# A change to a kernel

A Trainium2 kernel in raw Bass. Each change is traced through the code before it is run; then its result is given, and at the end why.

## The inputs

From the reference program:

~~~python
D_MODEL = 1024
BATCH = 1
SEQ = 256
DEPTH = 2
ATT_HEADS = 8
ATT_HEAD_DIM = 64
ATT_WIDTH = ATT_HEADS * ATT_HEAD_DIM
MOBA_BLOCK = 256
MOBA_TOPK = 3
MOBA_Q_CHUNK = 32
RET_HEADS = 4
RET_HEAD_DIM = 128
RET_WIDTH = RET_HEADS * RET_HEAD_DIM
RET_CHUNK = 128
ROPE_BASE = 10000.0
IN_PROJ_WIDTH = 3 * ATT_WIDTH + 4 * RET_WIDTH
D_FF = 2816
N_EXPERTS = 8
TOP_K = 2
EXPERT_D_FF = 2816
MOE_GROUP = 128
EPS = 1e-6
HEAD_DIM = 64
BLOCK_Q = 128
ROPE_THETA = 10000.0
GRID_W = 64
N_EVEN = (DEPTH + 1) // 2
N_ODD = DEPTH // 2
GMLP_GROUPS = 8
GMLP_GROUP_DIM = 64
GMLP_CHUNK = 128
GMLP_WIDTH = GMLP_GROUPS * GMLP_GROUP_DIM
DIFF_HEADS = 4
DIFF_D = 64
DIFF_V = 2 * DIFF_D
MLA_HEADS = 8
MLA_Q_RANK = 256
MLA_KV_RANK = 128
MLA_NOPE = 64
MLA_ROPE = 32
MLA_V = 64
GQA_Q_HEADS = 8
GQA_KV_HEADS = 2
GQA_GROUP = GQA_Q_HEADS // GQA_KV_HEADS
GQA_DIM = 64
EVEN_IN = 2 * GMLP_WIDTH + 2 * DIFF_HEADS * 2 * DIFF_D + DIFF_HEADS * DIFF_V
EVEN_OUT = GMLP_WIDTH + DIFF_HEADS * DIFF_V
def setup_inputs(seed=0):
    out = dict(first_inputs(seed))
    for name, value in second_inputs(seed + 1).items():
        if name != "x":
            out[name + "_2"] = value
    return out
def setup_inputs(seed=0):
    import zlib
    import numpy as np
    out = dict(_drawn_inputs(seed))
    spreads = {}
    factors = {'ret_out_g': 3.069,
     'ffn1_norm_2': 5.212,
     'ffn2_norm_2': 6.627,
     'ev_norm_2': 3.275,
     'ev_sgu_norm_2': 8.0,
     'ev_b_s_2': 7.55,
     'ev_q_norm_2': 8.0,
     'ev_k_norm_2': 8.0,
     'ev_lam_q1_2': 57.346,
     'ev_lam_k1_2': 56.753,
     'ev_lam_q2_2': 8.0,
     'ev_lam_k2_2': 5.119,
     'ev_sub_norm_2': 23.388,
     'od_norm_2': 8.0,
     'od_cq_norm_2': 8.0,
     'od_ckv_norm_2': 8.0,
     'od_mla_q_norm_2': 8.0,
     'od_mla_k_norm_2': 8.0,
     'od_gqa_q_norm_2': 8.0,
     'od_gqa_k_norm_2': 8.0}
    for name, (base, spread) in spreads.items():
        noise = np.random.default_rng([zlib.crc32(name.encode()), seed]).standard_normal(out[name].shape)
        drawn = base * np.exp(spread * noise) if base else spread * noise
        out[name] = __import__('jax').numpy.asarray(drawn.astype(out[name].dtype))
    for name, factor in factors.items():
        out[name] = (out[name] * factor).astype(out[name].dtype)
    return out
~~~

## The kernel

This version passes the check below. Parts that the changes do not touch are left out, as marked.

~~~python
import numpy as np
import concourse.bass as bass
import concourse.mybir as mybir
from concourse.alu_op_type import AluOpType as ALU
F32 = mybir.dt.float32
F32R = mybir.dt.float32r
BF16 = mybir.dt.bfloat16
U32 = mybir.dt.uint32
ACTF = mybir.ActivationFunctionType
AX = mybir.AxisListType
ds = bass.ds
P = 128
S = 256
NT = S // P
D = 1024
KD = D // P
FF = 2816
STEP_F = 256
STEPS = FF // STEP_F
NE = 8
SLAB = 512
RAW, SPL = 12, 6
# ... lines 23 to 37 stand in the diff
    def need(self, *marks):
        for sem, value in marks:
            if self.seen.get(sem.name, 0) < value:
                self.q.wait_ge(sem, value)
                self.seen[sem.name] = value
    def did(self, ins):
        ins.then_inc(self.sem, 1)
        self.count += 1
        return (self.sem, self.count)
    def run(self, marks, op, *args, **kw):
        self.need(*marks)
        return self.did(op(*args, **kw))
def program(nc, io, out, upto=13):
    sp, act, pe, dve = nc.sync, nc.scalar, nc.tensor, nc.vector
    SP, ACT, PE, DVE = (Engine(nc, q, n) for q, n in
                        ((sp, "sp_count"), (act, "act_count"), (pe, "pe_count"), (dve, "dve_count")))
    compute = (mybir.EngineType.Activation, mybir.EngineType.PE, mybir.EngineType.DVE)
    def sb(name, shape, dt=F32):
        return nc.alloc_sbuf_tensor(name, shape, dt)
    def over(name, shape, base, skip=0, dt=F32):
        return nc.alloc_sbuf_tensor_at(name, shape, dt, offset=base + skip)
    def sem(name):
        return nc.alloc_semaphore(name)
    raw = [sb(f"raw{i}", [P, 1024]) for i in range(RAW)]
    hi = [sb(f"hi{i}", [P, 1024], F32R) for i in range(SPL)]
    lo = [sb(f"lo{i}", [P, 1024], F32R) for i in range(SPL)]
    x = sb("x_res", [P, NT, D])
    gates = sb("gates", [P, 2, D])
    at_gates = nc.sbuf_base - 8192
    xn = sb("xn", [P, NT, D])
    at_xn = nc.sbuf_base - 8192
    aT = [sb("aT_hi", [P, KD, S], F32R), sb("aT_lo", [P, KD, S], F32R)]
    at = nc.sbuf_base
    proj = sb("proj", [P, NT, 3584])
    at_proj = at
    at = nc.sbuf_base
    qkT = sb("qkT", [P, 16, S])
    at_qkT = at
    at = nc.sbuf_base
    probs = sb("probs", [P, 2, NT * S])
    at_probs = at
    probsT = sb("probsT", [P, 2, NT * S])
    tables = sb("tables_sb", [P, sum(TABLES.values())])
    cols = sb("cols_sb", [P, P])
    rows = sb("rows", [P, sum(n for _, n in ROWS)])
    small = sb("small", [P, 256])
    gain_cols = sb("gain_cols", [P, 16])
    mod_cols = sb("mod_cols", [P, 32])
    zeros = sb("zeros", [1, SLAB], BF16)
    ones = sb("ones", [1, P])
    mod_rows = over("mod_rows", [P, 6 * D], at_proj)
    cs_wide = over("cs_wide", [P, KD, P], at_proj, 24 * 1024)
    silu_g = over("silu_g", [P, NT, STEP_F], at_proj)
    hid = over("hid", [P, NT, STEP_F], at_proj, 2048)
    hidT = [over("hidT_hi", [P, 2 * S], at_proj, 4096, F32R), over("hidT_lo", [P, 2 * S], at_proj, 6144, F32R)]
    cT = [over("cT_hi", [P, KD, P], at_qkT, 0, F32R), over("cT_lo", [P, KD, P], at_qkT, 4096, F32R)]
    vec_rows = over("vec_rows", [P, P], at_proj)
    bias_row = over("bias_row", [1, 2 * D], at_qkT, 8192)
    bias_ss2 = over("bias_ss2", [1, 2 * D], at_probs)
    rope_tmp = over("rope_tmp", [P, 2048], at_probs)
    k_full = over("k_full", [P, NT, 768], at_gates)
    probs_d = over("probs_d", [P, 4, NT * S], at_gates)
# ... lines 100 to 105 stand in the diff
    hT_full = over("hT_full", [P, KD, S], at_qkT)
    w_s = over("w_s", [P, 8, P], at_probs)
    w_sT = over("w_sT", [P, 8, P], at_probs, 4096)
    final_g = over("final_g", [P, D], at_probs)
    psum = [nc.alloc_psum_tensor(f"bank{i}", [P, 512], F32) for i in range(8)]
    col_at, n = {}, 0
    for name, k in COLUMNS:
        col_at[name] = n
        n += k
    n_cols = n
    row_at, n = {}, 0
# ... lines 117 to 123 left out
    def table(name):
        return tables[:, tab_at[name]:tab_at[name] + TABLES[name]]
    def col(name, k):
        return cols[:, col_at[name] + k:col_at[name] + k + 1]
    def row(name):
        return rows[:, row_at[name]:row_at[name] + dict(ROWS)[name]]
    ident = table("ident")
# ... lines 131 to 137 left out
    raw_full = [sem(f"raw_full{i}") for i in range(RAW)]
    hi_done, lo_done, unit_free = sem("hi_done"), sem("lo_done"), sem("unit_free")
    stage_units = [48, 36, FFN_UNITS, 48, 36, NE * FFN_UNITS, 0, FFN_UNITS, 28, FFN_UNITS, FFN_UNITS, 23, FFN_UNITS]
    total = sum(stage_units[:upto])
    st = {"load": 0, "split": 0, "use": 0, "lap": 0, "sp_lap": 0}
    def load(*parts):
        u, lap = st["load"], st["sp_lap"]
        st["load"] += 1
        slot = u % RAW
        if u >= RAW:
            sp.wait_ge(lo_done, u - RAW + 1 + 12 * lap)
        for dst, src in parts:
            sp.dma_start(dst(raw[slot]), src).then_inc(raw_full[slot], 32 // len(parts))
    def split_one():
        u, lap = st["split"], st["lap"]
        st["split"] += 1
        act.wait_ge(raw_full[u % RAW], 32 * (u // RAW + 1) + 32 * lap)
        if u >= SPL:
            act.wait_ge(unit_free, u - SPL + 1 + 12 * lap)
        act.activation(hi[u % SPL][:, :], raw[u % RAW][:, :], ACTF.Copy).then_inc(hi_done, 1)
        dve.wait_ge(hi_done, u + 1 + 12 * lap)
        dve.tensor_tensor(lo[u % SPL][:, :], raw[u % RAW][:, :], hi[u % SPL][:, :].bitcast(F32),
                          ALU.subtract).then_inc(lo_done, 1)
# ... lines 161 to 163 left out
    def unit(u, k=2, width=512):
        return [s[u % SPL][:, 0:k * width].rearrange("p (k n) -> p k n", k=k) for s in (hi, lo)]
    def passes(bank, left, right, first, last):
        for n, (a, b) in enumerate(((0, 0), (0, 1), (1, 0))):
            ins = pe.matmul(bank, left[a], right[b], start=first and n == 0, stop=last and n == 2)
        return ins
    def proj_load(w, c0, width, kd=KD):
        v = w[:, c0:c0 + width].rearrange("(k p) n -> p k n", p=P)
        for k in range(0, kd, 2):
            load((lambda r: r[:, :].rearrange("p (k n) -> p k n", k=2)[:, :, 0:width], v[:, k:k + 2, :]))
    bank_mark = [()] * 8
    def slab(width, evacuate, marks=(), kd=KD):
        u = st["use"]
        n_units = kd // 2
        split_to(u + n_units)
        for t in range(NT):
            PE.need(*bank_mark[t])
            for j in range(n_units):
                if t == 0:
                    pe.wait_ge(lo_done, u + j + 1)
                w = unit(u + j)
                for kk in range(2):
                    k = 2 * j + kk
                    if t == 0 and marks:
                        PE.need(marks[k])
                    ins = passes(psum[t][:, 0:width], [a[:, k, t * P:(t + 1) * P] for a in aT],
                                 [r[:, kk, 0:width] for r in w], k == 0, k == kd - 1)
                if t == NT - 1:
                    ins.then_inc(unit_free, 1)
            if t == 0:
                mark0 = PE.did(ins)
                bank_mark[0] = evacuate(0, psum[0][:, 0:width], mark0)
# ... lines 196 to 207 stand in the diff
            w = unit(u + j)
            for kk in range(2):
                k = 2 * j + kk
                if marks:
                    PE.need(marks[k])
                ins = passes(psum[t][:, :], [a[:, k, t * P:(t + 1) * P] for a in aT],
                             [r[:, kk, :] for r in w], k == 0, k == KD - 1)
# ... lines 215 to 257 stand in the diff
            for t in range(NT):
                for half in range(2):
                    ins = passes(psum[4 + 2 * t + half][:, :],
                                 [a[:, f * S + t * P:f * S + (t + 1) * P] for a in hidT],
                                 [r[:, half * SLAB:(half + 1) * SLAB] for r in w], False,
                                 last and f == 1)
            ins.then_inc(unit_free, 1)
    def ffn_load(gate, up, down):
        def gu(c):
            for k in range(UNITS_GU):
                load((lambda r: r[:, :].rearrange("p (k n) -> p k n", k=2)[:, :, 0:STEP_F], gate(c, 2 * k)),
                     (lambda r: r[:, :].rearrange("p (k n) -> p k n", k=2)[:, :, STEP_F:], up(c, 2 * k)))
        def dn(c):
            for f in range(2):
                load((lambda r: r[:, :], down(c, f)))
        gu(0)
        base, lap = st["load"], st["sp_lap"]
        with sp.Fori(0, (STEPS - 1) // 2) as i:
            st["sp_lap"] = lap + i
            for b in range(2):
                gu(2 * i + b + 1)
# ... lines 279 to 300 stand in the diff
            look_ahead(UNITS_D)
            pe_turn(g - 1, lap)
            hidT_split(u, g - 1, lap)
            pe_gate_up(1, u, g, lap)
            silu_mul(0, None, g, lap, weight)
            look_ahead(UNITS_GU)
            pe_down(u + UNITS_GU, g - 1, lap)
        def round_of(g, u, lap):
            for b in range(2):
                step(g + b, u + b * (UNITS_GU + UNITS_D), lap)
        pe_gate_up(0, u0, g0, lap, marks)
        silu_mul(0, None, g0, lap, weight)
        pe_gate_up(1, u0, g0, lap)
        look_ahead(UNITS_GU)
        g, u, split = g0 + 1, u0 + UNITS_GU, st["split"]
        with nc.Fori(0, looped, engines=compute) as i:
            st["lap"] = lap + i
            round_of(g, u, lap + i)
        st["lap"], st["split"] = lap, split + RAW * looped
        g, u = g + 2 * looped, u + RAW * looped
        if final:
            round_of(g, u, lap)
            g, u = g + 2, u + RAW
# ... lines 324 to 326 left out
        look_ahead(UNITS_D)
        pe_down(u, g - 1, lap)
        ffn["g"], st["use"] = g, u + UNITS_D
    x_mark = []
    mod_marks = []
    def fetch(name, *copies):
        landed = sem(name)
        ACT.need(*x_mark)
        for dst, src in copies:
            act.dma_start(dst, src).then_inc(landed, 16)
        return (landed, 16 * len(copies))
    def flat(name):
        v = io[name]
        return v.rearrange({1: "a -> a", 2: "a b -> (a b)", 3: "a b c -> (a b c)"}[len(v.shape)])
    start = fetch("small_in",
                  (tables[:, :], io["tables"]), (x[:, :, :], io["x"][0].rearrange("(t p) d -> p t d", p=P)),
                  *((vec_rows[col_at[n]:col_at[n] + k, :], flat(n).rearrange("(k p) -> k p", p=P)) for n, k in COLUMNS),
# ... lines 344 to 349 stand in the diff
    cols_in = DVE.run([m], dve.tensor_copy, cols[:, 0:n_cols], psum[3][:, 0:n_cols])
    bank_mark[3] = (cols_in,)
    x_mark[:] = [start]
    def rstd_of(ss, n, width, marks):
        v, r = tiny(width), tiny(width)
        a = DVE.run(marks, dve.tensor_scalar, v, ss, 1.0 / n, EPS, ALU.mult, ALU.add)
        b = ACT.run([a], act.activation, v, v, ACTF.Sqrt)
        return r, DVE.run([b], dve.reciprocal, r, v)
    def turn_to_aT(src, nk, marks, gain, bias=None, full=None, free=()):
        PE.need(*marks)
        for b in range(4, 8):
            PE.need(*bank_mark[b])
        done = []
        for k0 in range(0, nk, 2):
            b = 4 + k0 // 2
            ks = range(k0, min(k0 + 2, nk))
            bank = {k: psum[b][:, (k - k0) * S:(k - k0 + 1) * S] for k in ks}
            for k in ks:
                for t in range(NT):
                    ins = pe.transpose(bank[k][:, t * P:(t + 1) * P], src(t, k), ident)
            m = PE.did(ins)
            if bias is None:
                for k in ks:
                    h = ACT.run([m, *free], act.activation, aT[0][:, k, :], bank[k], ACTF.Identity, scale=gain(k))
                for k in ks:
                    done.append(DVE.run([h], dve.scalar_tensor_tensor, out=aT[1][:, k, :], in0=bank[k],
                                        scalar=gain(k), in1=aT[0][:, k, :].bitcast(F32), op0=ALU.mult,
                                        op1=ALU.subtract))
                bank_mark[b] = (done[-1],)
# ... lines 379 to 388 left out
    def normed(gain, bias=None, free=()):
# ... lines 390 to 392 left out
        r, m = rstd_of(ss, D, NT, sq)
        for t in range(NT):
            m = DVE.run([m], dve.tensor_scalar, xn[:, t, :], x[:, t, :], r[:, t:t + 1], None, ALU.mult)
        return turn_to_aT(lambda t, k: xn[:, t, k * P:(k + 1) * P], KD, [m], gain, bias,
                          hT_full if bias else None)
    def gated_add(t, half, bank, mark, gate=None, factor=1.0):
        xs = x[:, t, half * SLAB:(half + 1) * SLAB]
        if gate is None:
            x_mark[0] = DVE.run([mark, x_mark[0]], dve.scalar_tensor_tensor, out=xs, in0=bank,
                                scalar=factor, in1=xs, op0=ALU.mult, op1=ALU.add)
        else:
            tmp = xn[:, t, half * SLAB:(half + 1) * SLAB]
            a = DVE.run([mark], dve.tensor_tensor, tmp, bank,
                        gates[:, gate, half * SLAB:(half + 1) * SLAB], ALU.mult)
            x_mark[0] = DVE.run([a, x_mark[0]], dve.tensor_tensor, xs, xs, tmp, ALU.add)
        return (x_mark[0],)
    def add_ffn(mark, gate=None, factor=1.0):
        for t in range(NT):
            for half in range(2):
                b = 4 + 2 * t + half
                bank_mark[b] = gated_add(t, half, psum[b][:, :], mark, gate, factor)
        for b in range(3):
            bank_mark[b] = bank_mark[7]
    def dense_ffn(gate, up, down, marks, g=None, factor=1.0):
        final = st["use"] + FFN_UNITS == total
        ffn_load(gate, up, down)
        zero_y([m for b in range(4, 8) for m in bank_mark[b]])
# ... lines 420 to 426 stand in the diff
        return w[ds(c * STEP_F + f * P, P), :]
    mod_done = sem("mod_done")
    def conditioning(layer):
        w = io["ada_w"][layer]
        def load_round(c):
            for s in range(3):
                v = w[:, ds((3 * c + s) * SLAB, SLAB)].rearrange("(k p) n -> p k n", p=P)
                for k in range(0, KD, 2):
                    load((lambda r: r[:, :].rearrange("p (k n) -> p k n", k=2), v[:, k:k + 2, :]))
        n_rounds = 6 * D // SLAB // 3
        load_round(0)
        base, sp_lap = st["load"], st["sp_lap"]
        with sp.Fori(0, n_rounds - 1) as i:
            st["sp_lap"] = sp_lap + i
            load_round(i + 1)
        st["load"], st["sp_lap"] = base + 12 * (n_rounds - 1), sp_lap
        c8 = cols[:, col_at["c"]:col_at["c"] + KD]
        cs = tiny(KD)
        a = ACT.run([cols_in, x_mark[0]], act.activation, cs, c8, ACTF.Silu)
        a = DVE.run([a], dve.tensor_copy, cs_wide[:, :, :], cs.unsqueeze(2).to_broadcast([P, KD, P]))
        h = ACT.run([a, *bank_mark[0], *bank_mark[1]], act.activation, cT[0][:, :, :], cs_wide[:, :, :], ACTF.Copy)
        left_mark = DVE.run([h], dve.tensor_tensor, cT[1][:, :, :], cs_wide[:, :, :],
                            cT[0][:, :, :].bitcast(F32), ALU.subtract)
        ACT.need(x_mark[0])
        b_row = fetch(f"bias_in{layer}", *((dst[:, :], io["ada_b"][layer:layer + 1, D * c0:D * c1]) for dst, c0, c1 in
                      ((bias_row, 0, 2), (bias_g1, 2, 3), (bias_ss2, 3, 5), (bias_g2, 5, 6))))
        PE.need(left_mark)
        m0 = layer * 12
        def round_of(c, n, u, lap):
            for s in range(3):
                bank = psum[s]
# ... lines 458 to 460 left out
                for j in range(4):
                    pe.wait_ge(lo_done, u + 4 * s + j + 1 + 12 * lap)
# ... lines 463 to 467 left out
                    ins.then_inc(unit_free, 1)
                for _ in range(4):
                    split_one()
                act.wait_ge(unit_free, u + 4 * s + 4 + 12 * lap)
                act.activation(mod_rows[:, ds((3 * c + s) * SLAB, SLAB)], bank[:, :], ACTF.Copy).then_inc(mod_done, 1)
# ... lines 473 to 477 left out
        split = st["split"]
# ... lines 479 to 493 left out
        bank_mark[3] = (cm,)
        for b in range(4, 8):
            PE.need(*bank_mark[b])
        for g in range(2):
            for half in range(2):
                bank = psum[4 + 2 * g + half]
# ... lines 500 to 521 left out
    out_sem = sem("out_stored")
    def project(w, width, marks, kd=KD, at=0, func=None):
# ... lines 524 to 539 left out
    def project_out(w, marks, gate=None):
        for half in range(2):
# ... lines 542 to 544 left out
    def turn_heads(src, n, width, marks, at=0):
# ... lines 546 to 573 left out
    def group_norm(view, n, d, marks, gains=()):
# ... lines 575 to 585 left out
    def attention(n, width, q, k, v, scale, dst, marks, causal=False, pair=None):
# ... lines 587 to 590 left out
        turned_of, pv_of, ready = {}, {}, {}
        def scores(h):
# ... lines 593 to 622 left out
            if maps == 2:
                i = (h * 2) % len(bufs)
                w = []
                for t in range(NT):
                    j0, j1 = (t * 2) * n + h, (t * 2 + 1) * n + h
# ... lines 628 to 635 left out
        def turn(h):
            b = 2 + h % 2
            e = bufs[(h * maps) % len(bufs)]
            PE.need(*ready[h], *bank_mark[b])
            for kc in range(NT):
                for t in range(NT):
                    ins = pe.transpose(psum[b][:, kc * S + t * P:kc * S + (t + 1) * P],
                                       e[:, t * S + kc * P:t * S + (kc + 1) * P], ident)
            m = PE.did(ins)
            turned_of[h] = (m,)
            old = pv_of.get(h - 2, ())
            if causal:
                m = ACT.run([m, *old], act.activation, probsT[:, h % 2, :], psum[b][:, :], ACTF.Copy)
            else:
                m = DVE.run([m, *old], dve.tensor_copy, probsT[:, h % 2, :], psum[b][:, :])
            bank_mark[b] = (m,)
        def values(h):
            PE.need(*bank_mark[2 + h % 2])
            if h == 0:
                PE.need(*bank_mark[6], *bank_mark[7])
            for t in range(NT):
                last = t if causal else NT - 1
                for kc in range(last + 1):
                    ins = pe.matmul(psum[6 + t][:, h * width:(h + 1) * width],
                                    probsT[:, h % 2, kc * S + t * P:kc * S + (t + 1) * P], v(h, kc),
                                    start=kc == 0, stop=kc == last)
            pv_of[h] = (PE.did(ins),)
# ... lines 663 to 699 left out
        marks = normed(lambda k: gain_cols[:, k:k + 1], lambda k: mod_cols[:, k:k + 1], mod_marks)
# ... lines 701 to 749 left out
        marks = turn_to_aT(lambda t, k: xn[:, t, k * P:(k + 1) * P], KD, [*o_a, *o_r],
                           lambda k: col("att_out_g", 4 * layer + k) if k < 4 else col("ret_out_g", 4 * layer + k - 4))
        project_out(io["w_out"][layer], marks, gate=0)
    def even_mixer():
        marks = normed(lambda k: col("ev_norm_2", k))
# ... lines 755 to 786 left out
        bank_mark[2] = bank_mark[3] = (ga[-1],)
# ... lines 788 to 804 left out
        marks = turn_to_aT(lambda t, k: xn[:, t, k * P:(k + 1) * P], KD, [*ga, *o_b, sm],
                           lambda k: 1.0 if k < 4 else sub)
        project_out(io["ev_w_out_2"][0], marks)
    def odd_mixer():
        marks = normed(lambda k: col("od_norm_2", k))
# ... lines 810 to 818 left out
        for i, (c0, n) in enumerate(((CQ, 256), (CKV, 128))):
# ... lines 820 to 823 left out
        marks = turn_to_aT(lambda t, k: xn[:, t, k * P:(k + 1) * P], 3, cn,
                           lambda k: col("od_cq_norm_2", k) if k < 2 else col("od_ckv_norm_2", 0))
# ... lines 826 to 830 left out
        pe.wait_ge(lo_done, u + 1)
        kvm = []
        for i in range(4):
            half, t = i // 2, i % 2
# ... lines 835 to 840 left out
            else:
                ins.then_inc(unit_free, 1)
# ... lines 843 to 849 left out
        m2 = [*out_marks, *kvm]
# ... lines 851 to 885 left out
        marks = turn_to_aT(lambda t, k: xn[:, t, k * P:(k + 1) * P], KD, [*o_c, *o_d], lambda k: 1.0)
# ... lines 887 to 891 left out
    def route():
        rm = fetch("router_in", (router[:, :, :], io["router_w"][0].rearrange("(k p) e -> p k e", p=P)))
        marks = normed(lambda k: gain_cols[:, 8 + k:9 + k], lambda k: mod_cols[:, 16 + k:17 + k])
        PE.need(rm, *marks, *bank_mark[3])
        for t in range(NT):
            for k in range(KD):
                ins = pe.matmul(psum[3][:, t * NE:(t + 1) * NE], hT_full[:, k, t * P:(t + 1) * P],
                                router[:, k, :], start=k == 0, stop=k == KD - 1)
        m = PE.did(ins)
        for t in range(NT):
            lg, top, idx = tiny(NE), tiny(NE), tiny(NE)
            a = DVE.run([m], dve.tensor_copy, lg, psum[3][:, t * NE:(t + 1) * NE])
            b = DVE.run([a], dve.max, top, lg)
            iu = top_idx[:, :]
            b = DVE.run([b], dve.max_index, iu, top, lg)
            b = DVE.run([b], dve.tensor_copy, idx, iu)
            e, r = tiny(2), tiny(2)
            a = DVE.run([b], dve.tensor_tensor, e[:, 0:1], top[:, 1:2], top[:, 0:1], ALU.subtract)
            a = ACT.run([a], act.activation, e[:, 0:1], e[:, 0:1], ACTF.Exp)
            a = DVE.run([a], dve.tensor_scalar, e[:, 1:2], e[:, 0:1], 1.0, None, ALU.add)
            a = DVE.run([a], dve.reciprocal, r[:, 0:1], e[:, 1:2])
            a = DVE.run([a], dve.tensor_tensor, r[:, 1:2], r[:, 0:1], e[:, 0:1], ALU.mult)
            w = [tiny(NE), tiny(NE)]
            for i in range(2):
                a = DVE.run([a, b], dve.tensor_scalar, w[i], table("iota8"), idx[:, i:i + 1], r[:, i:i + 1],
# ... lines 917 to 923 stand in the diff
        base, sp_lap = st["load"], st["sp_lap"]
        with sp.Fori(0, NE // 2) as q:
            st["sp_lap"] = sp_lap + pair_rounds * q
            for z in range(2):
                ffn_load(*(lambda c, k, w=w: w[ds(q, 1), z, k * P:(k + 2) * P, ds(c * STEP_F, STEP_F)]
# ... lines 929 to 945 stand in the diff
        sq = [ACT.run([x_mark[0]], act.activation, xn[:, t, :], x[:, t, :], ACTF.Square,
                      accum_out=ss[:, t:t + 1]) for t in range(NT)]
        r, m = rstd_of(ss, D, NT, sq)
        for t in range(NT):
            x_mark[0] = DVE.run([m, fm], dve.scalar_tensor_tensor, out=x[:, t, :], in0=x[:, t, :],
                                scalar=r[:, t:t + 1], in1=final_g[:, :], op0=ALU.mult, op1=ALU.mult)
    def ffn_2(name, layer):
        marks = normed(lambda k: col(f"{name}_norm_2", 8 * layer + k))
        gu, dn = io[f"{name}_w_gu_2"][layer], io[f"{name}_w_down_2"][layer]
        dense_ffn(lambda c, k: cols_of(gu, c, k), lambda c, k: cols_of(gu, c, k, FF),
                  lambda c, f: rows_of(dn, c, f), marks, factor=0.5)
    def block_1_ffn():
        marks = normed(lambda k: gain_cols[:, 8 + k:9 + k], lambda k: mod_cols[:, 16 + k:17 + k])
# ... lines 959 to 966 left out
    assert st["use"] == st["load"] == st["split"] == total, (st, total)
    store_x()
def tables_of_shapes():
    f = np.float32
    pos = np.arange(S)
    out = {"ident": np.eye(P, dtype=f)}
    causal = np.where(pos[None, :] <= pos[:, None], 0.0, -1e30).astype(f)
    out["causal"] = causal.reshape(NT, P, S).transpose(1, 0, 2)
    gamma = np.log(1.0 - 2.0 ** (-5.0 - np.arange(4, dtype=np.float64)))
    diff = pos[None, :] - np.arange(P)[:, None]
    out["decay"] = (np.where(diff >= 0, np.exp(np.maximum(diff, 0)[None] * gamma[:, None, None]), 0.0)
                    * P ** -0.5).astype(f).transpose(1, 0, 2)
    def angles(p, dim):
        inv = f(10000.0) ** (-np.arange(dim // 2, dtype=f) / f(dim // 2))
        ang = p.astype(f)[:, None] * inv.astype(f)[None, :]
        return [g(ang).astype(f).reshape(NT, P, dim // 2).transpose(1, 0, 2) for g in (np.cos, np.sin)]
    for name, dim in (("ret", 128), ("diff", 64), ("mla", 32)):
        out[name + "_cos"], out[name + "_sin"] = angles(pos, dim)
    row_angle, col_angle = angles(pos // 64, 32), angles(pos % 64, 32)
# ... lines 986 to 991 stand in the diff
    from concourse.bass_utils import run_bass_kernel_spmd
    nc = bacc.Bacc("TRN2", target_bir_lowering=False, num_devices=1)
    arrays = {name: np.ascontiguousarray(a) for name, a in inputs.items()}
    arrays["tables"] = tables_of_shapes()
    io = {name: nc.dram_tensor(name, a.shape, mybir.dt.from_np(a.dtype), kind="ExternalInput").ap()
          for name, a in arrays.items()}
    out = nc.dram_tensor("out", (1, S, D), F32, kind="ExternalOutput").ap()
    program(nc, io, out)
    result = run_bass_kernel_spmd(nc, [arrays], core_ids=[0])
    return result.results[0]["out"]
~~~

## The check

Each version is built for the chip and then run in the instruction-level simulator with its race detector on. The run must end, and the outputs must be finite and agree with the reference within bounds. A version can fail by a data race, a semaphore race, a deadlock, NaN or inf, wrong values, a read of memory that it has not written, or a refusal by the build. The simulator fills memory that was never written with NaN and refuses most reads of bytes that still belong to an earlier tile.

## Change 1, to the kernel above

~~~diff
--- before.py
+++ after.py
@@ -23,15 +23,30 @@
 UNITS_GU, UNITS_D = 4, 2
 FFN_UNITS = STEPS * (UNITS_GU + UNITS_D)
 EPS = 1e-6
+SLOTS = P
 TABLES = {"ident": P, "causal": NT * S, "decay": 4 * S, "ret_cos": NT * 64, "ret_sin": NT * 64,
           "diff_cos": NT * 32, "diff_sin": NT * 32, "mla_cos": NT * 16, "mla_sin": NT * 16,
-          "gqa_cos": NT * 32, "gqa_sin": NT * 32, "iota8": NE}
+          "gqa_cos": NT * 32, "gqa_sin": NT * 32, "iota8": NE,
+          "iota": P, "before": P}
 COLUMNS = [("norm_mix_g", 16), ("norm_ffn_g", 16), ("ffn1_norm_2", 16), ("ffn2_norm_2", 16),
            ("ev_norm_2", 8), ("od_norm_2", 8), ("c", 8), ("att_out_g", 8), ("ret_out_g", 8),
            ("ev_b_s_2", 8), ("ev_sub_norm_2", 1), ("od_cq_norm_2", 2), ("od_ckv_norm_2", 1)]
 ROWS = [("ev_q_norm_2", 64), ("ev_k_norm_2", 64), ("ev_sgu_norm_2", 512), ("od_mla_q_norm_2", 96),
         ("od_mla_k_norm_2", 96), ("od_gqa_q_norm_2", 64), ("od_gqa_k_norm_2", 64),
         ("ev_lam_q1_2", 64), ("ev_lam_k1_2", 64), ("ev_lam_q2_2", 64), ("ev_lam_k2_2", 64)]
+class Rounds:
+    def __init__(self, nc, queue, name, per_round):
+        self.q, self.sem, self.per_round, self.count, self.round = queue, nc.alloc_semaphore(name), per_round, 0, 0
+    def need(self, *marks):
+        for sem, value in marks:
+            self.q.wait_ge(sem, value)
+    def run(self, marks, op, *args, **kw):
+        self.need(*marks)
+        return self.did(op(*args, **kw))
+    def did(self, ins):
+        ins.then_inc(self.sem, 1)
+        self.count += 1
+        return (self.sem, self.count + self.per_round * self.round)
 class Engine:
     def __init__(self, nc, queue, name):
         self.q, self.sem, self.count, self.seen = queue, nc.alloc_semaphore(name), 0, {}
@@ -100,6 +115,19 @@
     gq_pairs = over("gq_pairs", [P, NT, 4, P], at_gates)
     expert_w = sb("expert_w", [P, 2 * NE])
     top_idx = sb("top_idx", [P, 8], U32)
+    xn_split = [over("xn_hi", [P, NT, D], at_proj, 8192, F32R), over("xn_lo", [P, NT, D], at_proj, 16384, F32R)]
+    onehot = over("onehot", [P, 2, NT, P], at_proj, 24576, F32R)
+    onehotT = over("onehotT", [P, 2 * NT * P], at_proj, 26624, F32R)
+    x_full = over("x_full", [P, KD, P], at_probs, 4096)
+    ysum = over("ysum", [P, NT, D], at_qkT)
+    y_split = [over("y_hi", [P, D], at_qkT, 8192, F32R), over("y_lo", [P, D], at_qkT, 12288, F32R)]
+    ones_sq = sb("ones_sq", [P, P])
+    picked = sb("picked", [P, 2 * NE])
+    slot_of = sb("slot_of", [P, 2 * NE])
+    busiest = sb("busiest", [P, 1])
+    busiest_i = sb("busiest_i", [P, 1], mybir.dt.int32)
+    pair_w = sb("pair_w", [P, 2 * NT])
+    slot_w = sb("slot_w", [P, 2])
     bias_g1 = over("bias_g1", [1, D], at_xn + 8192)
     bias_g2 = over("bias_g2", [1, D], at_xn)
     router = over("router_sb", [P, KD, NE], at_probs)
@@ -196,12 +224,15 @@
                 st["use"] += n_units
                 split_to(u + n_units + 4)
         bank_mark[1] = evacuate(1, psum[1][:, 0:width], (unit_free, u + n_units))
-    gu_done, silu_done, hid_done = sem("gu_done"), sem("silu_done"), sem("hid_done")
-    turned, hidT_hi_done, hidT_lo_done = sem("turned"), sem("hidT_hi_done"), sem("hidT_lo_done")
-    ffn = {"g": 0}
+    class Events:
+        def __init__(self, name):
+            self.gu, self.silu, self.hid = sem(name + "_gu"), sem(name + "_silu"), sem(name + "_hid")
+            self.turned, self.hi, self.lo = sem(name + "_turned"), sem(name + "_hidT_hi"), sem(name + "_hidT_lo")
+    ev_dense, ev_all, ev_slots = Events("dense"), Events("all_tokens"), Events("slots")
+    ffn = {"g": 0, "ev": ev_dense}
     def pe_gate_up(t, u, g, lap, marks=()):
         if g > 0:
-            pe.wait_ge(hid_done, 2 * (g - 1) + t + 1 + 4 * lap)
+            pe.wait_ge(ffn["ev"].hid, 2 * (g - 1) + t + 1 + 4 * lap)
         for j in range(UNITS_GU):
             if t == 0:
                 pe.wait_ge(lo_done, u + j + 1 + 12 * lap)
@@ -215,43 +246,43 @@
             if t == 1:
                 ins.then_inc(unit_free, 1)
         if t == 0:
-            ins.then_inc(gu_done, 1)
+            ins.then_inc(ffn["ev"].gu, 1)
     def silu_mul(t, u_end, g, lap, weight):
         if t == 0:
-            act.wait_ge(gu_done, g + 1 + 2 * lap)
+            act.wait_ge(ffn["ev"].gu, g + 1 + 2 * lap)
         else:
             act.wait_ge(unit_free, u_end + 12 * lap)
         if g > 0:
-            act.wait_ge(hid_done, 2 * (g - 1) + t + 1 + 4 * lap)
-        act.activation(silu_g[:, t, :], psum[t][:, 0:STEP_F], ACTF.Silu).then_inc(silu_done, 1)
-        dve.wait_ge(silu_done, 2 * g + t + 1 + 4 * lap)
+            act.wait_ge(ffn["ev"].hid, 2 * (g - 1) + t + 1 + 4 * lap)
+        act.activation(silu_g[:, t, :], psum[t][:, 0:STEP_F], ACTF.Silu).then_inc(ffn["ev"].silu, 1)
+        dve.wait_ge(ffn["ev"].silu, 2 * g + t + 1 + 4 * lap)
         if g > 0:
-            dve.wait_ge(turned, g + 2 * lap)
+            dve.wait_ge(ffn["ev"].turned, g + 2 * lap)
         up = psum[t][:, STEP_F:2 * STEP_F]
         if weight is None:
             ins = dve.tensor_tensor(hid[:, t, :], silu_g[:, t, :], up, ALU.mult)
         else:
             ins = dve.scalar_tensor_tensor(out=hid[:, t, :], in0=silu_g[:, t, :], scalar=weight(t),
                                            in1=up, op0=ALU.mult, op1=ALU.mult)
-        ins.then_inc(hid_done, 1)
+        ins.then_inc(ffn["ev"].hid, 1)
     def pe_turn(g, lap):
-        pe.wait_ge(hid_done, 2 * g + 2 + 4 * lap)
+        pe.wait_ge(ffn["ev"].hid, 2 * g + 2 + 4 * lap)
         if g > 0:
-            pe.wait_ge(hidT_lo_done, g + 2 * lap)
+            pe.wait_ge(ffn["ev"].lo, g + 2 * lap)
         for f in range(2):
             for t in range(NT):
                 ins = pe.transpose(psum[2][:, f * S + t * P:f * S + (t + 1) * P],
                                    hid[:, t, f * P:(f + 1) * P], ident)
-        ins.then_inc(turned, 1)
+        ins.then_inc(ffn["ev"].turned, 1)
     def hidT_split(u_before, g, lap):
-        act.wait_ge(turned, g + 1 + 2 * lap)
+        act.wait_ge(ffn["ev"].turned, g + 1 + 2 * lap)
         act.wait_ge(unit_free, u_before + 12 * lap)
-        act.activation(hidT[0][:, :], psum[2][:, :], ACTF.Copy).then_inc(hidT_hi_done, 1)
-        dve.wait_ge(hidT_hi_done, g + 1 + 2 * lap)
+        act.activation(hidT[0][:, :], psum[2][:, :], ACTF.Copy).then_inc(ffn["ev"].hi, 1)
+        dve.wait_ge(ffn["ev"].hi, g + 1 + 2 * lap)
         dve.tensor_tensor(hidT[1][:, :], psum[2][:, :], hidT[0][:, :].bitcast(F32),
-                          ALU.subtract).then_inc(hidT_lo_done, 1)
+                          ALU.subtract).then_inc(ffn["ev"].lo, 1)
     def pe_down(u, g, lap, last=False):
-        pe.wait_ge(hidT_lo_done, g + 1 + 2 * lap)
+        pe.wait_ge(ffn["ev"].lo, g + 1 + 2 * lap)
         for f in range(2):
             pe.wait_ge(lo_done, u + f + 1 + 12 * lap)
             w = [s[(u + f) % SPL] for s in (hi, lo)]
@@ -279,22 +310,23 @@
                 dn(2 * i + b)
         st["load"], st["sp_lap"] = base + 12 * ((STEPS - 1) // 2), lap
         dn(STEPS - 1)
-    def zero_y(marks):
-        PE.need(*marks)
-        for b in range(4, 8):
+    def look_ahead(n):
+        for _ in range(n):
+            if st["split"] < total:
+                split_one()
+    def zero_y(marks, banks=range(4, 8)):
+        for mark in marks:
+            pe.wait_ge(*mark)
+        for b in banks:
             pe.matmul(psum[b][:, :], zeros[:, 0:P], zeros[:, :], start=True, stop=False)
-    def close_y():
-        for b in range(4, 8):
+    def close_y(counter, banks=range(4, 8)):
+        for b in banks:
             ins = pe.matmul(psum[b][:, :], zeros[:, 0:P], zeros[:, :], start=False, stop=True)
-        return PE.did(ins)
+        return counter.did(ins)
     def ffn_steps(marks=(), weight=None, final=False):
         g0, u0, lap = ffn["g"], st["use"], st["lap"]
         rounds = (STEPS - 1) // 2
         looped = rounds - 1 if final else rounds
-        def look_ahead(n):
-            for _ in range(n):
-                if st["split"] < total:
-                    split_one()
         def step(g, u, lap):
             pe_gate_up(0, u, g, lap)
             silu_mul(1, u, g - 1, lap, weight)
@@ -344,6 +376,7 @@
                   *((rows[:, row_at[n]:row_at[n] + k], flat(n).rearrange("(a n) -> a n", a=1).to_broadcast([P, k]))
                     for n, k in ROWS))
     z = DVE.did(dve.memset(zeros[:, :], 0.0))
+    DVE.did(dve.memset(ones_sq[:, :], 1.0))
     o = DVE.did(dve.memset(ones[:, :], 1.0))
     PE.need(z, o, start)
     m = PE.did(pe.transpose(psum[3][:, 0:n_cols], vec_rows[0:n_cols, :], ident[0:n_cols, 0:n_cols]))
@@ -420,7 +453,7 @@
         for b in range(3):
             PE.need(*bank_mark[b])
         ffn_steps(marks, final=final)
-        add_ffn(close_y(), g, factor)
+        add_ffn(close_y(PE), g, factor)
     def cols_of(w, c, k, c0=0):
         return w[k * P:(k + 2) * P, ds(c * STEP_F + c0, STEP_F)].rearrange("(k p) n -> p k n", p=P)
     def rows_of(w, c, f):
@@ -917,7 +950,21 @@
                             ALU.is_equal, ALU.mult)
             wt = DVE.run([a], dve.tensor_tensor, expert_w[:, t:2 * NE:2], w[0], w[1], ALU.add)
         bank_mark[3] = (a,)
-        return [*marks, wt]
+        a = DVE.run([wt], dve.tensor_scalar, picked[:, :], expert_w[:, :], 0.0, None, ALU.is_gt)
+        PE.need(a)
+        for c0, terms in ((16, (("before", 0),)), (24, ((None, 0), ("before", 1))), (32, ((None, 0), (None, 1)))):
+            for n, (left, t) in enumerate(terms):
+                ins = pe.matmul(psum[3][:, c0:c0 + NE], table(left) if left else ones_sq[:, :],
+                                picked[:, t:2 * NE:2], start=n == 0, stop=n == len(terms) - 1)
+        m = PE.did(ins)
+        for t in range(NT):
+            DVE.run([m], dve.scalar_tensor_tensor, out=slot_of[:, t:2 * NE:2], in0=psum[3][:, 16 + 8 * t:24 + 8 * t],
+                    scalar=1.0, in1=picked[:, t:2 * NE:2], op0=ALU.add, op1=ALU.mult)
+        a = DVE.run([m], dve.reduce_max, busiest[:, :], psum[3][:, 32:32 + NE], axis=AX.X)
+        bank_mark[3] = (a,)
+        b = DVE.run([a], dve.tensor_scalar, slot_of[:, :], slot_of[:, :], 1.0, None, ALU.subtract)
+        b = DVE.run([b], dve.tensor_copy, busiest_i[:, :], busiest[:, :])
+        return [*marks, wt, b]
     def moe(marks):
         gate, up, down = (io[n][0].rearrange("(q z) r c -> q z r c", z=2) for n in ("moe_w_gate", "moe_w_up", "moe_w_down"))
         pair_rounds = 2 * FFN_UNITS // RAW
@@ -929,17 +976,210 @@
                            .rearrange("a (k p) n -> p (a k) n", p=P) for w in (gate, up)),
                          lambda c, f: down[ds(q, 1), z, ds(c * STEP_F + f * P, P), :].rearrange("a p n -> p (a n)"))
         st["load"], st["sp_lap"] = base + NE * FFN_UNITS, sp_lap
-        zero_y([m for b in range(8) for m in bank_mark[b]])
-        PE.need(*marks)
-        DVE.need(*marks)
-        g, u, split = ffn["g"], st["use"], st["split"]
+        marks = [*marks, *(m for b in range(8) for m in bank_mark[b])]
+        for e in (PE, ACT, DVE):
+            e.need(*marks)
+        most = nc.values_load(busiest_i[0:1, 0:1], engines=compute, min_val=0, max_val=S)
+        before = dict(st)
+        with nc.If(most > SLOTS):
+            experts_on_all_tokens(pair_rounds)
+        after = dict(st)
+        st.update(before)
+        with nc.Else():
+            experts_on_slots(pair_rounds)
+        assert st == after
+        ffn["ev"] = ev_dense
+        for b in range(8):
+            bank_mark[b] = ()
+        for t in range(NT):
+            a = DVE.run([], dve.tensor_tensor, xn[:, t, :], ysum[:, t, :], gates[:, 1, :], ALU.mult)
+            x_mark[0] = DVE.run([a, x_mark[0]], dve.tensor_tensor, x[:, t, :], x[:, t, :], xn[:, t, :], ALU.add)
+        for b in range(8):
+            bank_mark[b] = (x_mark[0],)
+    def experts_on_all_tokens(pair_rounds):
+        g0, ffn["g"], ffn["ev"] = ffn["g"], 0, ev_all
+        u, split = st["use"], st["split"]
+        pe_end, dve_end = Rounds(nc, pe, "all_pe_end", 1), Rounds(nc, dve, "all_dve_end", 4)
+        zero_y([])
         with nc.Fori(0, NE // 2, engines=compute) as q:
             for z in range(2):
                 st["lap"] = pair_rounds * q
                 ffn_steps(weight=lambda t: expert_w[:, ds(4 * q + 2 * z + t, 1)])
         st["lap"], st["split"], st["use"] = 0, split + NE * FFN_UNITS, u + NE * FFN_UNITS
-        ffn["g"] = g + NE * STEPS
-        add_ffn(close_y(), 1)
+        ffn["g"] = g0
+        m = close_y(pe_end)
+        for t in range(NT):
+            for half in range(2):
+                m2 = dve_end.run([m], dve.tensor_copy, ysum[:, t, half * SLAB:(half + 1) * SLAB],
+                                 psum[4 + 2 * t + half][:, :])
+        dve_end.need(m2)
+    def experts_on_slots(pair_rounds):
+        ev = ev_slots
+        R = {"act": Rounds(nc, act, "slots_act", 2 + 2 * (KD + 2)), "pe": Rounds(nc, pe, "slots_pe", 3 + 2 * (1 + NT)),
+             "dve": Rounds(nc, dve, "slots_dve", 1 + 2 * NT + 2 * (2 * KD + 2 + 2 * NT))}
+        A, B, V = R["act"], R["pe"], R["dve"]
+        once = Rounds(nc, act, "slots_xn_hi", 1), Rounds(nc, dve, "slots_xn_lo", 2)
+        h = once[0].run([], act.activation, xn_split[0][:, :, :], xn[:, :, :], ACTF.Copy)
+        m = once[1].run([h], dve.tensor_tensor, xn_split[1][:, :, :], xn[:, :, :],
+                        xn_split[0][:, :, :].bitcast(F32), ALU.subtract)
+        zero = once[1].run([], dve.memset, ysum[:, :, :], 0.0)
+        pe.wait_ge(*m)
+        dve.wait_ge(*zero)
+        def gate_up(j0, u, g, lap, z):
+            if j0 == 0 and g > 1:
+                pe.wait_ge(ev.hid, g - 1 + 2 * lap)
+            for j in (j0, j0 + 1):
+                pe.wait_ge(lo_done, u + j + 1 + 12 * lap)
+                w = unit(u + j)
+                for kk in range(2):
+                    k = 2 * j + kk
+                    ins = passes(psum[g % 2][:, :], [a[:, k, z * P:(z + 1) * P] for a in aT],
+                                 [r[:, kk, :] for r in w], k == 0, k == KD - 1)
+                ins.then_inc(unit_free, 1)
+        def hidden(u_end, g, lap):
+            act.wait_ge(unit_free, u_end + 12 * lap)
+            if g > 1:
+                act.wait_ge(ev.hid, g - 1 + 2 * lap)
+            act.activation(silu_g[:, g % 2, :], psum[g % 2][:, 0:STEP_F], ACTF.Silu).then_inc(ev.silu, 1)
+            dve.wait_ge(ev.silu, g + 1 + 2 * lap)
+            if g > 1:
+                dve.wait_ge(ev.turned, g - 1 + 2 * lap)
+            dve.tensor_tensor(hid[:, g % 2, :], silu_g[:, g % 2, :], psum[g % 2][:, STEP_F:], ALU.mult)\
+               .then_inc(ev.hid, 1)
+        def turn(g, lap):
+            pe.wait_ge(ev.hid, g + 1 + 2 * lap)
+            if g > 0:
+                pe.wait_ge(ev.lo, g + 2 * lap)
+            for f in range(2):
+                ins = pe.transpose(psum[2][:, f * P:(f + 1) * P], hid[:, g % 2, f * P:(f + 1) * P], ident)
+            ins.then_inc(ev.turned, 1)
+        def turned_split(u_before, g, lap):
+            act.wait_ge(ev.turned, g + 1 + 2 * lap)
+            act.wait_ge(unit_free, u_before + 12 * lap)
+            act.activation(hidT[0][:, 0:S], psum[2][:, 0:S], ACTF.Copy).then_inc(ev.hi, 1)
+            dve.wait_ge(ev.hi, g + 1 + 2 * lap)
+            dve.tensor_tensor(hidT[1][:, 0:S], psum[2][:, 0:S], hidT[0][:, 0:S].bitcast(F32),
+                              ALU.subtract).then_inc(ev.lo, 1)
+        def down(u, g, lap):
+            pe.wait_ge(ev.lo, g + 1 + 2 * lap)
+            for f in range(2):
+                pe.wait_ge(lo_done, u + f + 1 + 12 * lap)
+                for half in range(2):
+                    ins = passes(psum[4 + half][:, :], [a[:, f * P:(f + 1) * P] for a in hidT],
+                                 [s[(u + f) % SPL][:, half * SLAB:(half + 1) * SLAB] for s in (hi, lo)], False, False)
+                ins.then_inc(unit_free, 1)
+        def gather(q, dve_before):
+            w4 = V.run([], dve.tensor_copy, pair_w[:, :], expert_w[:, ds(4 * q, 4)])
+            for z in range(2):
+                for t in range(NT):
+                    oh = V.run([], dve.tensor_scalar, onehot[:, z, t, :], table("iota"),
+                               slot_of[:, ds(4 * q + 2 * z + t, 1)], None, ALU.is_equal)
+            B.need(w4, oh)
+            banks = {0: (6, 7), 1: (4, 5)}
+            got = {}
+            for z in range(2):
+                for k in range(KD):
+                    bank = psum[banks[z][k // 4]][:, (k % 4) * P:(k % 4 + 1) * P]
+                    for n, (t, part) in enumerate(((0, 0), (0, 1), (1, 0), (1, 1))):
+                        ins = pe.matmul(bank, xn_split[part][:, t, k * P:(k + 1) * P], onehot[:, z, t, :],
+                                        start=n == 0, stop=n == 3)
+                got[z] = B.did(ins)
+            for z in range(2):
+                for t in range(NT):
+                    pe.transpose(psum[3][:, (2 * z + t) * P:(2 * z + t + 1) * P], onehot[:, z, t, :].bitcast(F32), ident)
+            for z in range(2):
+                for t in range(NT):
+                    ins = pe.matmul(psum[0][:, z:z + 1], onehot[:, z, t, :].bitcast(F32),
+                                    pair_w[:, 2 * z + t:2 * z + t + 1], start=t == 0, stop=t == 1)
+            wm = B.did(ins)
+            ready = {}
+            for z in range(2):
+                A.need(got[z])
+                V.need(got[z])
+                for k in range(KD):
+                    bank = psum[banks[z][k // 4]][:, (k % 4) * P:(k % 4 + 1) * P]
+                    f = V.run([], dve.tensor_scalar, x_full[:, k, :], bank, gain_cols[:, 8 + k:9 + k],
+                              mod_cols[:, 16 + k:17 + k], ALU.mult, ALU.add)
+                    h = A.run([f], act.activation, aT[0][:, k, z * P:(z + 1) * P], x_full[:, k, :], ACTF.Copy)
+                    ready[z] = V.run([h], dve.tensor_tensor, aT[1][:, k, z * P:(z + 1) * P], x_full[:, k, :],
+                                     aT[0][:, k, z * P:(z + 1) * P].bitcast(F32), ALU.subtract)
+                if z == 0:
+                    t1 = A.run([wm], act.activation, onehotT[:, :], psum[3][:, :], ACTF.Copy)
+                    t2 = A.run([wm], act.activation, slot_w[:, :], psum[0][:, 0:2], ACTF.Copy)
+            return ready, t1, t2
+        def give_back(z, y_mark, t_marks):
+            A.need(y_mark)
+            for half in range(2):
+                h = A.run([], act.activation, y_split[0][:, half * SLAB:(half + 1) * SLAB], psum[4 + half][:, :],
+                          ACTF.Identity, scale=slot_w[:, z:z + 1])
+                l = V.run([h], dve.scalar_tensor_tensor, out=y_split[1][:, half * SLAB:(half + 1) * SLAB],
+                          in0=psum[4 + half][:, :], scalar=slot_w[:, z:z + 1],
+                          in1=y_split[0][:, half * SLAB:(half + 1) * SLAB].bitcast(F32), op0=ALU.mult, op1=ALU.subtract)
+            def products():
+                B.need(l)
+                for t in range(NT):
+                    for half in range(2):
+                        bank = psum[(6 + half) if t == 0 else (3, 7)[half]] if False else psum[6 + half]
+                        if t == 1 and half == 0:
+                            B.need(*added)
+                        for part in range(2):
+                            ins = pe.matmul(bank[:, :], onehotT[:, (2 * z + t) * P:(2 * z + t + 1) * P],
+                                            y_split[part][:, half * SLAB:(half + 1) * SLAB], start=part == 0, stop=part == 1)
+                    m = B.did(ins)
+                    added = []
+                    for half in range(2):
+                        ys = ysum[:, t, half * SLAB:(half + 1) * SLAB]
+                        added.append(V.run([m], dve.tensor_tensor, ys, ys, psum[6 + half][:, :], ALU.add))
+                return added[-1]
+            return l, products
+        u, split = st["use"], st["split"]
+        with nc.Fori(0, NE // 2, engines=compute) as q:
+            for r in R.values():
+                r.count, r.round = 0, q
+            lap = pair_rounds * q
+            st["lap"] = lap
+            ready, t1, t2 = gather(q, None)
+            pending = None
+            for z in range(2):
+                g, un = STEPS * z, u + FFN_UNITS * z
+                B.need(ready[z])
+                gate_up(0, un, g, lap, z)
+                gate_up(2, un, g, lap, z)
+                look_ahead(UNITS_GU)
+                if pending:
+                    last = pending[1]()
+                    zero_y([pending[0]], (4, 5))
+                else:
+                    zero_y([ready[1]], (4, 5))
+                g, un = g + 1, un + UNITS_GU
+                here = st["split"]
+                with nc.Fori(0, (STEPS - 1) // 2, engines=compute) as i:
+                    for b in range(2):
+                        gg, uu, ll = g + b, un + 6 * b, lap + i
+                        st["lap"] = ll
+                        gate_up(0, uu, gg, ll, z)
+                        hidden(uu, gg - 1, ll)
+                        turn(gg - 1, ll)
+                        look_ahead(UNITS_D)
+                        turned_split(uu, gg - 1, ll)
+                        gate_up(2, uu, gg, ll, z)
+                        look_ahead(UNITS_GU)
+                        down(uu + UNITS_GU, gg - 1, ll)
+                st["lap"], st["split"] = lap, here + RAW * (STEPS - 1) // 2
+                g, un = g + STEPS - 1, un + 6 * (STEPS - 1)
+                hidden(un, g - 1, lap)
+                turn(g - 1, lap)
+                turned_split(un, g - 1, lap)
+                look_ahead(UNITS_D)
+                down(un, g - 1, lap)
+                pending = give_back(z, close_y(B, (4, 5)), (t1, t2))
+            last = pending[1]()
+            B.need(last)
+            A.need(last)
+            V.need(last)
+            for r in R.values():
+                assert r.count == r.per_round, (r.sem.name, r.count)
+        st["lap"], st["split"], st["use"] = 0, split + NE * FFN_UNITS, u + NE * FFN_UNITS
     def final_norm():
         fm = fetch("final_g_in", (final_g[:, :], io["final_norm_g"].rearrange("(a n) -> a n", a=1).to_broadcast([P, D])))
         ss = tiny(NT)
@@ -986,6 +1226,8 @@
     for i, n in enumerate(("gqa_cos", "gqa_sin")):
         out[n] = np.concatenate([row_angle[i], col_angle[i]], axis=2)
     out["iota8"] = np.tile(np.arange(NE, dtype=f), (P, 1))
+    out["iota"] = np.tile(np.arange(P, dtype=f), (P, 1))
+    out["before"] = np.triu(np.ones((P, P), f), 1)
     return np.concatenate([np.ascontiguousarray(out[n]).reshape(P, -1) for n in TABLES], axis=1).astype(f)
 def kernel(**inputs):
     import concourse.bacc as bacc
~~~

### Trace

1. Hunks in order:
 - Constants: `SLOTS`, tables `iota` and `before`, class `Rounds` (semaphore value = count + per_round * round).
 - Buffers: `xn_split`, `onehot`, `onehotT` over proj; `x_full` over probs; `ysum`, `y_split` over qkT; several small ones.
 - FFN semaphores move into `Events`, three sets.
 - `look_ahead` is hoisted; `zero_y` and `close_y` take banks and a counter.
 - `ones_sq` memset; `add_ffn(close_y(PE), ...)`.
 - `route` computes `picked`, `slot_of`, `busiest` in bank 3, columns 16 to 39.
 - `moe` loads the busiest count and picks `experts_on_all_tokens` or `experts_on_slots`. The slot path uses banks 0 to 7.
 - Host tables are extended.

2. Overlay bytes. silu_g, hid and hidT end at at_proj+8192; xn_split covers 8192..24576, onehot 24576..26624, onehotT 26624..28672, and proj holds 2*3584*4 = 28672. ysum covers qkT 0..8192, y_hi and y_lo reach 16384, and qkT is 16384. x_full covers 4096..8192 from at_probs, ending with probsT, while the router lies at 0..256. No two live ones meet. hT_full shares ysum's bytes, but its last PE read precedes the logits mark that `moe` waits on.

3. `route`. `before` is strictly upper triangular, so the product at token m sums `picked` over p < m. The second tile adds all of tile 0. Adding 1, multiplying by `picked` and subtracting 1 gives -1 for unpicked tokens, which never equals an iota value. PE waits on `a` before using bank 3, and DVE waits on `m`. `ones_sq` is set before memset `o`, which PE waits on. Values are sound.

4. Rounds constants. ACT: 16 h plus t1, t2, plus 2 per give_back = 22, and 2 + 2*10 = 22. PE: 3 in gather, then close 1 plus products 2 per expert = 9, and 3 + 2*3 = 9. DVE: 1 + 4 + 32 + 2*(2+4) = 49, and 1 + 4 + 2*22 = 49. All agree.

5. Steps in a slot expert. Does the skipped `if g > 1` wait in the loop body matter when i >= 1 and the static gg is 1? At i=1, b=0, the real step is 3 and PE writes bank 1. PE has already executed `turn` for real step 1, which waited for hid of step 1, the last reader of bank 1. For hidden of real step 2, ACT has passed `turned_split` of step 1, and DVE has waited on `hi` of step 1, so both imply step 0 was turned. Each round gives 22 hid increments, and lap 11*q times 2 is 22*q. These waits agree.

6. Ring of units. Assuming four units are split ahead on entry, the first look_ahead gives u+8 = un+4. In a body, gate_up uses uu..uu+3, look_ahead(2) reaches uu+6, and the later four reach uu+10. Splitting uu+9 waits for unit_free uu+4, which gate_up supplies. No cycle arises.

7. give_back. `l` follows `h` for both halves, so banks 4 and 5 are free at `zero_y([pending[0]], (4, 5))`. In products, t=1 waits on `added`. The next expert's writes to y_split wait on y_mark, which PE raises after these products. End of round: all three engines wait `last`, so onehot, pair_w and banks 6, 7 are reusable.

8. gather and bank 0. PE does `pe.matmul(psum[0][:, z:z+1], ...)` and raises `wm`. The reader is `t2 = A.run([wm], act.activation, slot_w[:, :], psum[0][:, 0:2], ACTF.Copy)`, issued on ACT after the eight h of z=0 and after t1. Who holds PE off bank 0 until t2 has read? After gather, PE executes `B.need(ready[z])` with z=0. ready[0] is the DVE subtraction for k=7, which waited for ACT's h of k=7 only. t1 and t2 come after that h on ACT, so ready[0] says nothing of them.

9. Next PE action: `gate_up(0, un, g, lap, z)` with g=0, writing `psum[g % 2]` = bank 0, all 512 columns. Its hid wait is skipped (g=0). Its other wait is `lo_done` >= u+1+12*lap. By step 6 that unit was split earlier on ACT and DVE, ahead of t1 and t2, so this wait gives no order either.

10. Could a mark of t1 or t2 reach PE elsewhere? `t_marks` is passed to give_back and is never used there. PE's wait on ready[1] in `zero_y` stands after both gate_up calls of expert 0. Thus the first bank 0 matmul, with start set, has no path from t2's read. In time the overlap is plausible: the DVE subtraction is 128 elements, while ACT has a 512-element copy t1 before it reaches t2. By the Trainium skill's PSUM page, TensorE writing and ScalarE reading one bank and quadrant together is a collision, and here the columns also overlap (0 and 1). This recurs each round q = 0..3.

11. Bank 3 and t1: the transposes precede `wm`, and no PE write to bank 3 follows until the next round. In give_back, h runs on ACT after t1 and DVE's `l` follows it; PE waits on `l`. That closes.

12. Which branch? 256 tokens choose 2 of 8, a mean of 64 per expert, so a busiest count at or below 128 is likely and the slot path runs. In the other path the inner FFN keeps its waits, and its g=0 skips at an expert's start are covered by PE's earlier turns, as in step 5.

13. Operands: the gather multiplies F32R by F32R, and transposes and weight sums view onehot as F32 with F32 partners. GpSimd touches nothing. No build fault shows.

14. Weighing: the unordered pair of step 10 sits in the path expected to run, in its first round, before any wrong value could reach the output. The expected failure is a data race on bank 0 between ACT's slot_w copy and the first gate_up matmul.

Verdict before the run: it fails with a data race (chance of passing: 8 in 100).

### Result

The version failed with a data race.

~~~text
PsumBankConflict: PSUM bank conflict (core 0): Activation READ(bank0) and the earlier PE WRITE(bank0) both use PSUM bank 0, partitions 0-31, and nothing orders them: the earlier instruction is PE instruction #2869 and engine Activation is only synchronized with PE instructions through #2858.
Prior Instruction I-7055 :  PE Matmult out=[dt.float32@bank0_set:[[512, 128], [1, 512]]] in=[dt.float32r@lo1_set+512:[[1024, 128], [1, 512]], dt.float32r@aT_hi_set+768:[[2048, 128], [1, 128]]] start_tensor_calc=False stop_tensor_calc=False tile_size=(128, 128) tile_position=(0, 0) 
Current Instruction I-6953 : ACT Activation wait:S[slots_pe]>=R[Activation_tmp_6948] out=[dt.float32@slot_w_set:[[2, 128], [1, 2]]] in=[dt.float32@bank0_set:[[512, 128], [1, 2]], 0, 1, 0] func=ActivationFunctionType.Copy  update:S[slots_act]++1
~~~

## Trying a fix

Steps 8 to 10 found it. Activation READ(bank0) is t2's copy into `slot_w`. PE #2869, from `lo1` and `aT_hi+768`, is expert 0's k=3 product, eleventh after `wm`'s matmul #2858. PE must wait for `t2`; no other printed place repeats the slip.

~~~diff
--- before.py
+++ after.py
@@ -1143,5 +1143,5 @@
             for z in range(2):
                 g, un = STEPS * z, u + FFN_UNITS * z
-                B.need(ready[z])
+                B.need(ready[z], t2)
                 gate_up(0, un, g, lap, z)
                 gate_up(2, un, g, lap, z)
~~~

PE now reaches `gate_up` only after ACT has read bank 0, and since `t1` precedes `t2`, bank 3 is read by then too. The copy `t2` waits for `wm`, which PE has already raised, and for z=0's gather, so no cycle forms. No increment is added, so the `Rounds` counts hold; waiting again at z=1 is harmless. The remaining risk is a fault hidden later in the slot path, in left-out code or in the numbers. Chance of passing: 83 in 100.

The patched version passed the check.

The run passed, so the message's race is gone and none that it hid shows; the patched version was not run on a chip. The added `t2` cures the fault: PE writes bank 0 only after ACT's read. It gives up the overlap of the first `gate_up` with `t1` and `t2`; at z=1 the wait adds nothing. Issuing `t2` before the loop that sets `ready` would also serve, as `ready[0]` would then follow it.

## Why change 1 failed

The rule comes from the message, and the Trainium skill's PSUM page agrees: two engines on one bank and quadrant must be ordered. Before the change PE waited in `zero_y` for the marks of all eight banks ahead of the experts' first `gate_up`, and no ACT read of bank 0 came in between.

A chip would meet the same missing order. That page gives PSUM_COLLISION with status 1004 and wrong read data for an overlap, and a late `t2` would read gate sums as weights.

The trace in hindsight. Steps 8 to 10 decided it, and the message names their pair. Recounts agree: 22, 9 and 49 marks, 22 hid increments per round, and the overlay bytes of step 2. Steps 6 and 9 rest on four units being split ahead on entry, which the left-out lines decide; the result supports step 9's claim that `lo_done` gave no order. `slots_pe` in the message also settles step 12's guess that the slot path is built and run. The all-token branch is not shown to have run, in the failing or in the patched version.

To carry over. When a small PSUM result is parked in a bank that the next stage reuses, check that a mark TensorE waits on is ordered after that bank's reader, on the reader's own queue or through another engine that waited for it. Check too whether the reuse skips its usual wait on the first step, as g=0 does here.
